# A change to a kernel

A Trainium2 kernel in Tile. Each change is traced through the code before it is run; then its result is given, and at the end why.

## The inputs

From the reference program:

~~~python
D_MODEL = 1024
BATCH = 1
SEQ = 512
DEPTH = 2
N_MIXERS = 2
N_RWKV_LAYERS = (DEPTH + 1) // 2
N_GMLP_LAYERS = DEPTH // 2
N_MEM = 256
RWKV_HEAD = 64
RWKV_HEADS = D_MODEL // RWKV_HEAD
LORA_DECAY = 64
LORA_AAA = 64
LORA_GATE = 160
GN_EPS = 64e-5
GMLP_CHUNK = 128
GMLP_WIDTH = 2 * D_MODEL
GMLP_GROUP_DIM = 128
GMLP_GROUPS = GMLP_WIDTH // GMLP_GROUP_DIM
XATTN_HEADS = 4
XATTN_HEAD_DIM = D_MODEL // XATTN_HEADS
D_FF = 2816
RMS_EPS = 1e-6
kernel_name = "rwkv7_gmlp_interleaved_macaron_memxattn"
~~~

The reference program's inputs, by name, type and shape:

~~~text
x: float32 [1, 512, 1024]
mem: float32 [1, 256, 1024]
mem_norm: float32 [1024]
mem_w_kv: float32 [1024, 2048]
ffn1_norm: float32 [2, 1024]
ffn1_w_in: float32 [2, 1024, 5632]
ffn1_w_out: float32 [2, 2816, 1024]
mix_norm: float32 [2, 1024]
xattn_norm: float32 [2, 1024]
xattn_wq: float32 [2, 1024, 1024]
xattn_wo: float32 [2, 1024, 1024]
ffn2_norm: float32 [2, 1024]
ffn2_w_in: float32 [2, 1024, 5632]
ffn2_w_out: float32 [2, 2816, 1024]
rwkv_mu: float32 [1, 6, 1024]
rwkv_w_rkv: float32 [1, 1024, 3072]
rwkv_w0: float32 [1, 1024]
rwkv_w1: float32 [1, 1024, 64]
rwkv_w2: float32 [1, 64, 1024]
rwkv_a0: float32 [1, 1024]
rwkv_a1: float32 [1, 1024, 64]
rwkv_a2: float32 [1, 64, 1024]
rwkv_g1: float32 [1, 1024, 160]
rwkv_g2: float32 [1, 160, 1024]
rwkv_k_k: float32 [1, 1024]
rwkv_k_a: float32 [1, 1024]
rwkv_r_k: float32 [1, 16, 64]
rwkv_ln_w: float32 [1, 1024]
rwkv_ln_b: float32 [1, 1024]
rwkv_w_o: float32 [1, 1024, 1024]
gmlp_w_uv: float32 [1, 1024, 4096]
gmlp_v_norm: float32 [1, 2048]
gmlp_w_s: float32 [1, 16, 128, 128]
gmlp_b_s: float32 [1, 16, 128]
gmlp_w_o: float32 [1, 2048, 1024]
final_norm: float32 [1024]
~~~

## The kernel

This version passes the check below. Parts that the changes do not touch are left out, as marked.

~~~python
import math
from contextlib import ExitStack
import numpy as np
import concourse.bass as bass
import concourse.tile as tile
from concourse import mybir
F32 = mybir.dt.float32
F32R = mybir.dt.float32r
AF = mybir.ActivationFunctionType
ALU = mybir.AluOpType
PSUM = bass.MemoryType.PSUM
DRAM = bass.MemoryType.DRAM
P = 128
C = 1024
T = 512
NT = T // P
KC = C // P
NF = 22
NMEM = 256
N_L1 = KC * 288
HID = 2048
CH = 64
NCH = T // CH
RMS_EPS = 1e-6
GN_EPS = 64e-5
DECAY = math.exp(-0.5)
MU, W0, A0, KK, KA, RK, VN = 0, 6, 7, 8, 9, 10, 11
NCOL = 13
I_ID, I_MA, I_M32, I_IND, I_SEL = 0, 128, 256, 288, 512
NCON = 640
FFN_GROUPS = (range(0, 6), range(6, 14), range(14, 22))
class Trunk:
    def __init__(self, ctx, tc, ins, out, plan):
# ... lines 34 to 38 left out
        self.const = ctx.enter_context(tc.tile_pool(name="const", bufs=1))
        self.dram = ctx.enter_context(tc.tile_pool(name="dram", bufs=1, space=DRAM))
        self.small = ctx.enter_context(tc.tile_pool(name="small", bufs=2))
        self.con = self.const.tile([P, NCON], F32, name="con")
        nc.sync.dma_start(self.con, ins["consts"])
        self.cols = self.const.tile([P, NCOL, KC], F32, name="cols")
        nc.sync.dma_start(self.cols, ins["cols"])
        self.mhalf = self.const.tile([P, 32], F32, name="mhalf")
        nc.gpsimd.memset(self.mhalf, -0.5)
        self.ident = self.con[:, I_ID : I_ID + P]
        self.kv_scr = [self.dram.tile([P, 1024], F32, name=f"kv_scr{h}") for h in range(4)]
        self.m_scr = self.dram.tile([2, P, 1024], F32, name="m_scr")
        self.mem_todo = True
        self.x_scr = self.dram.tile([NT, P, C], F32, name="x_scr")
    def pool(self, stack, name, bufs, side=None, space=None):
        kw = dict(name=name, bufs=bufs, reuse_waits="tile")
        if side:
            kw["side"] = side
        if space:
            kw["space"] = space
        return stack.enter_context(self.tc.tile_pool(**kw))
    def open_w(self, stack, raw, split):
        self.wraw = self.pool(stack, "wraw", raw)
        self.wspl = self.pool(stack, "wspl", split)
    def open_main(self, stack):
        self.psp = self.pool(stack, "psp", 8, space=PSUM)
        self.open_w(stack, 3, 5)
        self.xp = self.pool(stack, "xp", 1)
        self.actp = self.pool(stack, "actp", 2)
        self.t2 = self.pool(stack, "t2", 2)
        self.tA = self.pool(stack, "tA", 2)
        self.gp = self.pool(stack, "gp", 1)
    def psum(self):
        return self.psp.tile([P, 512], F32, tag="ps", name="ps")
    def act_tile(self, name):
        hi = self.actp.tile([P, KC, T], F32R, tag="a_hi", name=name + "_hi")
        lo = self.actp.tile([P, KC, T], F32R, tag="a_lo", name=name + "_lo")
        return hi, lo
    def split(self, hi, lo, src, eng=None):
        self.nc.scalar.copy(hi, src)
        for i in range(0, hi.shape[-1], 512) if eng is self.nc.gpsimd else ():
            s = slice(i, i + 512)
            eng.tensor_tensor(lo[:, s], src[:, s], hi[:, s].bitcast(F32), ALU.subtract)
        if eng is not self.nc.gpsimd:
            self.nc.vector.tensor_tensor(lo, src, hi.bitcast(F32), ALU.subtract)
    def wload(self, src, n=1024, eng=None):
        raw = self.wraw.tile([P, n], F32, tag="raw", name="wraw")
        self.nc.sync.dma_start(raw, src)
        hi = self.wspl.tile([P, n], F32R, tag="whi", name="whi")
        lo = self.wspl.tile([P, n], F32R, tag="wlo", name="wlo")
        self.split(hi, lo, raw, eng)
        return hi, lo
    def mm3(self, ps, l, r, start, stop):
        mm = self.nc.tensor.matmul
        mm(ps, l[0], r[0], start=start, stop=False)
        mm(ps, l[0], r[1], start=False, stop=False)
        mm(ps, l[1], r[0], start=False, stop=stop)
    def gemm_a(self, ps, w, act, n0=0, n1=T, nk=KC):
        for k in range(nk):
            self.mm3(
                ps[:, n0:n1],
                [q[:, k * P : (k + 1) * P] for q in w],
                [q[:, k, n0:n1] for q in act],
                k == 0,
                k == nk - 1,
            )
    def gemm_b(self, act, src, nch, evac, nt=NT, nbs=2, stag=0, lead=0, first=None):
        nk = 2 * nch
        for nb in range(nbs):
            ps = [self.psum() for _ in range(nt)]
            st = stag if nb == nbs - 1 else nch if lead and nb == 0 else 0
            def step(t, ch, w):
                for a in range(2):
                    k = 2 * ch + a
                    self.mm3(
                        ps[t],
                        [q[:, k, t * P : (t + 1) * P] for q in act],
                        [q[:, a * 512 : (a + 1) * 512] for q in w],
                        k == 0,
                        k == nk - 1,
                    )
# ... lines 120 to 123 left out
            ws = [self.wload(src(nb, ch)) for ch in range(nch - st, nch)]
            if first and nb == 0:
                first()
            for t in range(nt):
                for i, w in enumerate(ws):
                    step(t, nch - st + i, w)
                if self.defer and st and (nb or t >= lead - 1 or not lead):
                    self.flush(1)
                evac(t, nb, ps[t])
    def bcast_row(self, pool, row, n, tag):
        t = pool.tile([P, n], F32, tag=tag, name=tag)
        self.nc.scalar.dma_start(t, row.partition_broadcast(P))
        return t
    def sumsq(self, src, n, eps, prev=None):
        nc = self.nc
        for i in range(0, src.shape[-1], 512):
            junk = self.t2.tile([P, 512], F32, tag="t2b", name="junk")
            ss = self.small.tile([P, 1], F32, tag="ss", bufs=4, name="ss")
            nc.scalar.activation(junk, src[:, i : i + 512], AF.Square, accum_out=ss)
            ms = self.small.tile([P, 1], F32, tag="ms", bufs=8, name="ms")
            nc.vector.tensor_scalar(ms, ss, 1.0 / n, eps if prev is None else prev, ALU.mult, ALU.add)
            prev = ms
        return prev
    def rsqrt(self, ms):
        rs = self.small.tile([P, 1], F32, tag="rs", bufs=4, name="rs")
        self.nc.gpsimd.tensor_tensor(rs, ms, self.mhalf[:, 0:1], ALU.pow)
        return rs
    def rstd(self, src, n, eps):
        return self.rsqrt(self.sumsq(src, n, eps))
    def norm_t(self, src, gain, dst, ms=None, xn=None):
        nc = self.nc
        ms = self.sumsq(src, C, RMS_EPS) if ms is None else self.sumsq(src[:, 512:], C, RMS_EPS, ms)
        rs = self.rsqrt(ms)
        xn = self.tA.tile([P, 1024], F32, tag="xn", name="xn") if xn is None else xn
# ... lines 158 to 160 left out
        def transposes():
            for h in range(2):
                ps = self.psum()
                for j in range(4):
                    k = 4 * h + j
                    nc.tensor.transpose(ps[:, j * P : (j + 1) * P], xn[:, k * P : (k + 1) * P], self.ident)
                dst(h, ps.rearrange("p (k t) -> p k t", k=4))
        return transposes
    def norm_into(self, act, t, src, gain, ms=None):
        def dst(h, ps):
            sl = (slice(None), slice(4 * h, 4 * h + 4), slice(t * P, (t + 1) * P))
            self.split(act[0][sl], act[1][sl], ps)
        return self.norm_t(src, gain, dst, ms)
    def load_x(self, src):
        self.x = self.xp.tile([P, NT, C], F32, tag="x", name="x")
        for t in range(NT):
            self.nc.sync.dma_start(self.x[:, t, :], src[t])
    def begin(self, i):
# ... lines 179 to 185 left out
        if kind == "rwkv":
            self.hT = self.r1.tile([P, KC, T + 1], F32, tag="h", name="hT")
            self.nc.gpsimd.memset(self.hT[:, :, 0:1], 0.0)
            self.pre = self.r1.tile([P, N_L1 + 2 * C], F32, tag="L", name="pre")
            self.nc.scalar.dma_start(self.pre[:, :N_L1], self.ins["lora_1"])
        else:
            self.nT = self.act_tile("nT")
    def norm_next(self, i, t, ms=None):
# ... lines 194 to 196 left out
        if kind == "final":
            ms = self.sumsq(src, C, RMS_EPS) if ms is None else self.sumsq(src[:, 512:], C, RMS_EPS, ms)
            rs = self.rsqrt(ms)
            y = self.tA.tile([P, 1024], F32, tag="xn", name="y")
# ... lines 201 to 205 left out
        elif kind == "rwkv":
            nc.sync.dma_start(self.x_scr[t], src)
            def dst(h, ps):
                nc.scalar.copy(self.hT[:, 4 * h : 4 * h + 4, 1 + t * P : 1 + (t + 1) * P], ps)
            o = N_L1 + (t % 2) * C
            return self.norm_t(src, self.gain, dst, ms, self.pre[:, o : o + C])
        else:
            return self.norm_into(self.nT, t, src, self.gain, ms)
    def add_x(self, scale, final, nxt):
        def evac(t, nb, ps):
            xs = self.x[:, t, nb * 512 : (nb + 1) * 512]
            if scale == 1.0:
                self.nc.vector.tensor_tensor(xs, ps, xs, ALU.add)
            else:
                self.nc.vector.scalar_tensor_tensor(xs, ps, scale, xs, ALU.mult, ALU.add)
            if final and nb == 0:
                if t == 0:
                    self.begin(nxt)
                mss[t] = self.sumsq(xs, C, RMS_EPS)
            if final and nb == 1:
                self.defer.append(self.norm_next(nxt, t, mss[t]))
        mss = {}
        return evac
    def flush(self, n=None):
        for _ in range(len(self.defer) if n is None else n):
            self.defer.pop(0)()
    def ffn(self, l, which, nxt):
# ... lines 233 to 236 left out
        def finish(hT, j, pg, pu):
            s = self.t2.tile([P, T], F32, tag="t2a", name="silu")
            nc.scalar.activation(s, pg, AF.Silu)
            h = self.t2.tile([P, T], F32, tag="t2b", name="h")
            nc.vector.tensor_tensor(h, pu, s, ALU.mult)
            self.split(hT[0][:, j, :], hT[1][:, j, :], h)
        for gi, fs in enumerate(FFN_GROUPS):
# ... lines 244 to 257 left out
            for j in range(j0, len(fs)):
# ... lines 259 to 262 left out
                finish(hT, j, pg, pu)
                if gi == 0 and j == 3 and self.mem_todo:
                    self.mem_prep()
                elif gi == 1 and j == 1:
                    self.flush()
            last = gi == len(FFN_GROUPS) - 1
            c0 = fs[0] // 2
            self.gemm_b(
# ... lines 271 to 273 left out
                self.add_x(0.5, last, nxt),
                stag=len(fs) // 2 if last else 0,
            )
    def mem_prep(self):
        nc = self.nc
        self.mem_todo = False
        gain = self.tA.tile([P, C], F32, tag="xn", name="mgain")
        nc.scalar.dma_start(gain, self.ins["mem_norm"].partition_broadcast(P))
        for t in range(2):
            m = self.tA.tile([P, C], F32, tag="m", name="m")
            nc.scalar.dma_start(m, self.ins["mem"][t * P : (t + 1) * P, :])
            def dst(h, ps, t=t):
                o = self.t2.tile([P, 4, P], F32, tag="t2a", name="mo")
                nc.scalar.copy(o, ps)
                d = self.m_scr[h].rearrange("p (k t) -> p k t", k=4)
                nc.scalar.dma_start(d[:, :, t * P : (t + 1) * P], o)
            self.defer.append(self.norm_t(m, gain, dst, xn=m))
    def mem_load(self):
        mT = self.r1.tile([P, 2, KC, NMEM], F32R, tag="h", name="mT")
        for i in range(4):
            raw = self.wraw.tile([P, 512], F32, tag="raw", name="mraw")
            self.nc.sync.dma_start(raw, self.m_scr[i // 2][:, (i % 2) * 512 : (i % 2) * 512 + 512])
            self.split(*[mT[:, j, 2 * i : 2 * i + 2, :].rearrange("p k t -> p (k t)") for j in range(2)], raw)
        self.mT = mT[:, 0], mT[:, 1]
    def mem_k(self):
# ... lines 299 to 301 left out
        for i in range(2 * KC):
# ... lines 303 to 308 left out
            for k in range(4):
# ... lines 310 to 316 left out
                if k % 2 == 1:
                    yield
            if h == 1:
                o = self.mst.tile([P, NMEM], F32, tag="kst", name="kst")
                nc.scalar.copy(o, ps[:, :NMEM])
                nc.sync.dma_start(self.kv_scr[f // 2][:, (f % 2) * 256 : (f % 2) * 256 + 256], o)
    def mem_v(self):
# ... lines 324 to 326 left out
        for i in range(2 * KC):
# ... lines 328 to 333 left out
            for t in range(2):
                self.mm3(ps[t], [q[:, k, t * P : (t + 1) * P] for q in self.mT], w, k == 0, k == KC - 1)
                yield
            if k == KC - 1:
                for t in range(2):
                    for j in range(2):
                        o = self.mst.tile([P, 256], F32, tag="kst", name="vst")
                        nc.scalar.copy(o, ps[t][:, j * 256 : (j + 1) * 256])
                        nc.sync.dma_start(self.kv_scr[2 * nb + j][:, 512 + t * 256 : 768 + t * 256], o)
    def attn(self, l, nxt):
# ... lines 344 to 347 left out
        with ExitStack() as st:
# ... lines 349 to 364 left out
            def scores(h):
                kv[h] = self.wload(self.kv_scr[h])
                out = []
                for tp in range(2):
# ... lines 369 to 380 left out
                    mx = self.small.tile([P, 2], F32, tag="mx", name="mx")
                    nc.vector.tensor_reduce(mx, ps3, mybir.AxisListType.X, ALU.max)
                    nm = self.small.tile([P, 2], F32, tag="nm", name="nm")
                    nc.vector.tensor_scalar(nm, mx, -1.0 / 16.0, None, ALU.mult)
                    sm = self.small.tile([P, 2], F32, tag="sm", name="sm")
                    p = smp.tile([P, 2, NMEM], F32, tag="p", name="p")
# ... lines 387 to 395 left out
                    rc = self.small.tile([P, 2], F32, tag="rc", name="rc")
# ... lines 397 to 401 left out
            def values(h, p):
                ph = ptp.tile([P, 2, T], F32R, tag="ph", name="ph")
                pl = ptp.tile([P, 2, T], F32R, tag="pl", name="pl")
                for mc in range(2):
                    ps = self.psum()
                    for t in range(NT):
                        nc.tensor.transpose(
                            ps[:, t * P : (t + 1) * P], p[t // 2][:, t % 2, mc * P : (mc + 1) * P], self.ident
                        )
# ... lines 411 to 424 left out
            values(3, pend)
            self.gemm_b(oT, lambda nb, ch: wo[nb, ch], 4, self.add_x(1.0, True, nxt), stag=3)
    def gmlp(self, l, nxt):
        nc = self.nc
        ins = self.ins
        nT = self.nT
        with ExitStack() as st:
            vp = self.pool(st, "vp", 1)
            v = vp.tile([P, NT, HID], F32, name="v")
            ws = vp.tile([P, 16, P], F32, name="ws")
            bs = vp.tile([P, 16, P], F32, name="bs")
            nc.scalar.dma_start(ws, ins["gmlp_w_sT"])
            nc.scalar.dma_start(bs.rearrange("p g t -> p (g t)"), ins["gmlp_b_s"].partition_broadcast(P))
            nc.gpsimd.affine_select(
                ws, ws, pattern=[[0, 16], [1, P]], compare_op=ALU.is_ge, fill=0.0, base=0, channel_multiplier=-1
            )
            def evac_v(t, nb, ps):
                nc.scalar.activation(v[:, t, nb * 512 : (nb + 1) * 512], ps, AF.Gelu_apprx_tanh)
                if nb == 3:
                    rs = self.rstd(v[:, t, :], HID, RMS_EPS)
                    nc.vector.tensor_scalar(v[:, t, :], v[:, t, :], rs, None, ALU.mult)
            self.gemm_b(nT, lambda nb, ch: ins["gmlp_w_v"][nb, ch], 4, evac_v, nbs=4, lead=2)
            for half in range(2):
                us = self.act_tile("us")
                for j in range(8):
# ... lines 450 to 452 left out
                    u = self.t2.tile([P, T], F32, tag="t2a", name="u")
                    nc.scalar.activation(u, pu, AF.Gelu_apprx_tanh)
                    pv = self.psum()
                    for t in range(NT):
                        nc.tensor.matmul(
                            pv[:, t * P : (t + 1) * P],
                            v[:, t, g * P : (g + 1) * P],
                            ws[:, g, :],
                            start=True,
                            stop=True,
                        )
                    m = self.t2.tile([P, NT, P], F32, tag="t2b", name="m")
# ... lines 465 to 476 left out
                self.gemm_b(
# ... lines 478 to 480 left out
                    self.add_x(1.0, half == 1, nxt),
                    stag=4 if half == 1 else 0,
                )
    def rwkv(self, st):
        nc = self.nc
        r2 = self.pool(st, "r2", 1)
        self.AR = r2.tile([P, KC, NCH, P], F32, name="AR")
        self.BK = r2.tile([P, KC, NCH, P], F32, name="BK")
        self.D = r2.tile([P, KC, NCH], F32, name="D")
        self.bon = r2.tile([P, NT, 16], F32, name="bon")
        self.sg = r2.tile([P, T], F32, name="sg"), r2.tile([32, T], F32, name="sg2")
        self.TT = [r2.tile([P, 32, 64], F32, name="TT0"), None]
        self.ivp = self.pool(st, "ivp", 1)
        scp = self.pool(st, "scp", 2, side="right", space=PSUM)
        self.sc = lambda: scp.tile([P, 512], F32, tag="sc", name="sc")
# ... lines 496 to 499 left out
    def rwkv_in(self, st, prologue):
# ... lines 501 to 503 left out
        AR, BK = self.AR, self.BK
# ... lines 505 to 508 left out
        tp = self.pool(tmps, "tp", 2)
        mm = nc.tensor.matmul
        act = nc.scalar.activation
        omu = self.const.tile([P, 6, KC], F32, name="omu")
        nc.vector.tensor_scalar(omu, self.cols[:, 0:6, :], -1.0, 1.0, ALU.mult, ALU.add)
        oka = self.const.tile([P, KC], F32, name="oka")
        nc.vector.tensor_scalar(oka, self.cols[:, KA, :], -1.0, 1.0, ALU.mult, ALU.add)
        nkk = self.const.tile([P, KC], F32, name="nkk")
        nc.vector.tensor_scalar(nkk, self.cols[:, KK, :], -1.0, None, ALU.mult)
        ind = self.const.tile([P, 224], F32R, name="ind")
        nc.vector.tensor_copy(ind, self.con[:, I_IND : I_IND + 224])
        sel = self.const.tile([P, P], F32R, name="sel")
        nc.vector.tensor_copy(sel, self.con[:, I_SEL : I_SEL + P])
        c3 = lambda ap: ap.rearrange("p (c t) -> p c t", c=NCH)
        halves = (slice(0, 64), slice(64, 128))
        def xmix(m, ct):
            t1 = tp.tile([P, T], F32, tag="xm1", name="xm1")
            act(t1, hT[:, ct, 0:T], AF.Identity, scale=col(MU + m, ct))
            xm = tp.tile([P, T], F32, tag="xm2", name="xm2")
            nc.vector.scalar_tensor_tensor(
                xm, hT[:, ct, 1 : T + 1], omu[:, m, ct : ct + 1], t1, ALU.mult, ALU.add
            )
            return xm
        ep_ = self.pool(tmps, "ep_", 1)
        def tmp(tag, dt=F32):
            return ep_.tile([P, T + 1], dt, tag=tag, name=tag, bufs=1 + (tag[0] == "s"))
        with ExitStack() as sl:
            lp = self.pool(sl, "lora", 1)
            lx = self.pool(sl, "lx", 6)
            scm, twa = tmp("fe")[:, :T], tmp("em")[:, :T]
            nc.gpsimd.memset(scm, 1.0)
            nc.gpsimd.memset(c3(scm)[:, :, 0:1], 0.0)
            w2 = lp.tile([P, C], F32, name="w2")
            nc.scalar.dma_start(w2, ins["lora_2"])
            w2s = [lp.tile([P, C], F32R, name=f"w2{i}") for i in range(2)]
            self.split(*w2s, w2)
            tws = [lp.tile([P, T], F32R, name=f"tw{i}") for i in range(2)]
            w1 = self.pre[:, :N_L1].rearrange("p (k m) -> p k m", k=KC)
            pwa, pg, pg2 = [self.psum() for _ in range(3)]
            for half in range(2):
                s = slice(256 * half, 256 * half + 256)
                for ct in range(KC):
                    f = dict(start=ct == 0, stop=ct == KC - 1)
                    h = hT[:, ct, 256 * half + 1 : 256 * half + 257]
                    dx = lx.tile([P, 256], F32, tag="dx", bufs=3, name="dx")
                    nc.gpsimd.tensor_tensor(dx, hT[:, ct, s], h, ALU.subtract)
                    xw, xa, xg = [lx.tile([P, 256], F32, tag="xm", name="xm") for _ in range(3)]
                    for m, z in ((1, xw), (4, xa), (5, xg)):
                        nc.vector.scalar_tensor_tensor(z, dx, col(MU + m, ct), h, ALU.mult, ALU.add)
                    mm(pwa[0:64, s], w1[:, ct, 0:64], xw, **f)
                    mm(pwa[64:128, s], w1[:, ct, 64:128], xa, **f)
                    mm(pg[0:64, s], w1[:, ct, 128:192], xg, **f)
                    mm(pg[64:128, s], w1[:, ct, 192:256], xg, **f)
                    mm(pg2[0:32, s], w1[:, ct, 256:288], xg, **f)
                self.flush()
            act(twa[0:64], pwa[0:64, :], AF.Tanh)
            nc.vector.tensor_copy(twa[64:128], pwa[64:128, :])
            self.split(*tws, twa)
            sg, sg2 = self.sg
            act(sg, pg, AF.Sigmoid)
            act(sg2, pg2[:32, :], AF.Sigmoid)
            L = self.r1.tile([P, KC, T], F32, tag="L", name="L")
            for ct in range(KC):
                cs = slice(ct * P, ct * P + P)
                ps = self.psum()
                self.mm3(ps, [z[0:64, cs] for z in w2s], [z[0:64] for z in tws], True, True)
                s = lx.tile([P, T], F32, tag="s", bufs=2, name="s")
                act(s, ps, AF.Sigmoid, bias=col(W0, ct))
                nc.vector.tensor_tensor_scan(L[:, ct, :], scm, s, 0.0, ALU.mult, ALU.add)
                ps = self.psum()
                self.mm3(ps, [z[64:128, cs] for z in w2s], [z[64:128] for z in tws], True, True)
                act(AR[:, ct, :, 64:128], c3(ps), AF.Sigmoid, bias=col(A0, ct))
            act(self.D, L.rearrange("p k (c t) -> p k c t", c=NCH)[:, :, :, CH - 1], AF.Exp, scale=-DECAY)
        xsp = self.pool(st, "xsp", 8, side="right")
        queue, inv = [], [self.inverse(0), self.inverse(1)]
        now = [0]
        ready, ahead = [False, False], list(range(8))
        def pump(n=1):
            for _ in range(n):
                while queue:
                    if next(queue[0], 1) is None:
                        break
                    queue.pop(0)
            if inv[0] is not None:
                if ready[0] and now[0] >= 0 and next(inv[0], 1) is not None:
                    inv[0] = None
            elif inv[1] is not None and ready[1] and (ahead or self.ttp):
                ahead[:1] = []
                if next(inv[1], 1) is not None:
                    inv[1] = None
        def headsums(ps, parts, eng):
            vs, hs = {}, {}
            for i in range(6):
                if i < 4:
                    vs[i] = parts(i)
                if 0 <= i - 2 < 4:
                    l = ind[:, 32 * (5 - i) : 32 * (5 - i) + P]
                    for j, z in enumerate(hs.pop(i - 2)):
                        mm(ps, l, z, start=i == 2 and j == 0, stop=i == 5 and j == 1)
                if 0 <= i - 1 < 4:
                    hs[i - 1] = tmp("sh", F32R)[:, :T], tmp("sl", F32R)[:, :T]
                    self.split(*hs[i - 1], vs.pop(i - 1), eng)
                yield
        def post_k(nb):
            pn = acc.tile([P, 512], F32, tag="acc", name="pn")
            def part(i):
                ct = 4 * nb + i
                raw, a = AR[:, ct, :, 0:64], AR[:, ct, :, 64:128]
                sq = tmp("sq")[:, :T]
                act(c3(sq), raw, AF.Square, scale=col(KK, ct))
                fe, em = tmp("fe")[:, :T], tmp("em")[:, :T]
                act(em, L[:, ct, :], AF.Exp, scale=DECAY)
                act(c3(fe), a, AF.Identity, scale=col(KA, ct), bias=oka[:, ct : ct + 1])
                nc.vector.tensor_tensor(fe, fe, em, ALU.mult)
                nc.gpsimd.tensor_tensor(a, a, c3(em), ALU.mult)
                for par, rows in enumerate(halves):
                    ko = 64 - 64 * par
                    eng = nc.gpsimd if par else nc.vector
                    eng.tensor_tensor(BK[rows, ct, :, ko : ko + 64], raw[rows], c3(fe[rows]), ALU.mult)
                return sq
            yield from headsums(pn, part, nc.vector)
            n1 = tmp("sq")[:, :T]
            nc.vector.tensor_scalar(n1, pn, 1e-24, None, ALU.max)
            n2 = tmp("fe")[:, :T]
            nc.vector.transpose(n2, n1)
            n3 = tmp("em")[:, :T]
            nc.gpsimd.memset(n3, 0.0)
            b3 = lambda ap: ap.rearrange("p (b h) -> p b h", b=16)[:, :, 0:2]
            yield
            act(b3(n2), b3(n2), AF.Sqrt)
            nc.vector.reciprocal(b3(n3), b3(n2))
            yield
            n4 = tmp("sq")[:, :T]
            nc.vector.transpose(n4, n3)
            ih = tmp("sh", F32R)[:, :T]
            il = tmp("sl", F32R)[:, :T]
            self.split(ih, il, n4)
            yield
            yield
            for i in range(4):
                ct = 4 * nb + i
                rs = slice(32 * i, 32 * i + 32)
                ps = sc()
                mm(ps, sel[rs], ih[rs], start=True, stop=False)
                mm(ps, sel[rs], il[rs], start=False, stop=True)
                ep = tmp("em")
                act(ep[:, 1:], L[:, ct, :], AF.Exp, scale=-DECAY)
                nc.gpsimd.memset(c3(ep[:, 0:T])[:, :, 0:1], 1.0)
                kn = tmp("fe")[:, :T]
                raw, a = AR[:, ct, :, 0:64], AR[:, ct, :, 64:128]
                nc.vector.scalar_tensor_tensor(c3(kn), raw, nkk[:, ct : ct + 1], c3(ps), ALU.mult, ALU.mult)
                nc.gpsimd.tensor_tensor(raw, c3(kn), c3(ep[:, 0:T]), ALU.mult)
                for par, rows in enumerate(halves):
                    bo = 64 * par
                    nc.vector.scalar_tensor_tensor(
                        BK[rows, ct, :, bo : bo + 64], a[rows], -1.0, c3(kn[rows]), ALU.mult, ALU.mult
                    )
                yield
            ready[nb] = True
        def post_r(nb):
            pb = acc.tile([P, 512], F32, tag="acc", name="pb")
            def part(i):
                ct = 4 * nb + i
                ep = tmp("em")[:, :T]
                act(ep, L[:, ct, :], AF.Exp, scale=-DECAY)
                r = AR[:, ct, :, 64:128]
                nc.vector.tensor_tensor(r, r, c3(ep), ALU.mult)
                q = tmp("sq")[:, :T]
                for par, rows in enumerate(halves):
                    ko = 64 - 64 * par
                    nc.vector.scalar_tensor_tensor(
                        c3(q[rows]),
                        r[rows],
                        self.cols[rows, RK, ct : ct + 1],
                        BK[rows, ct, :, ko : ko + 64],
                        ALU.mult,
                        ALU.mult,
                    )
                return q
            yield from headsums(pb, part, nc.gpsimd)
            bs = tmp("sq")[:, :T]
            nc.vector.tensor_copy(bs, pb)
            yield
            ps = sc()
            for t in range(NT):
                nc.tensor.transpose(ps[:, t * P : (t + 1) * P], bs[:, t * P : (t + 1) * P], self.ident)
            nc.vector.tensor_copy(
                self.bon[:, :, 8 * nb : 8 * nb + 8].rearrange("p t (i h) -> p t i h", i=4),
                ps.rearrange("p (t i h) -> p t i h", t=NT, i=4)[:, :, :, 0:2],
            )
        def evac_k(nb, f, ps):
            nc.scalar.copy(AR[:, 4 * nb + f, :, 0:64], c3(ps))
            if f == 3:
                queue.append(post_k(nb))
        def evac_r(nb, f, ps):
            if f == 0:
                while not ready[nb]:
                    pump()
            nc.scalar.copy(AR[:, 4 * nb + f, :, 64:128], c3(ps))
            if f == 3:
                queue.append(post_r(nb))
        def evac_v(nb, t, ps):
            if nb == 0 and t == 0:
                while queue:
                    pump()
                tmps.close()
                self.v = self.r1.tile([P, NT, C], F32, tag="L", name="v")
            nc.scalar.copy(self.v[:, t, nb * 512 : (nb + 1) * 512], ps)
            if nb == 0 and t == 3:
                queue.append(prologue())
        projs = ((2, 1, evac_k), (0, 0, evac_r), (3, 2, evac_v))
        steps = [(p, nb, k) for p in range(3) for nb in range(2) for k in range(KC)]
        xs, ws = {}, {}
        def prepare(i):
            if i >= len(steps):
                return
            p, nb, k = steps[i]
            m, wi, _ = projs[p]
            ws[i] = self.wload(ins["rwkv_w_rkv"][wi, nb, k // 2][:, (k % 2) * 512 : (k % 2) * 512 + 512], 512, nc.gpsimd if p == 2 or (p == 1 and k % 9 == 1) else nc.vector)
            if nb == 0:
                xm = xmix(m, k)
                xh = xsp.tile([P, 2, T], F32R, tag="xs", name="xs")
                nc.scalar.copy(xh[:, 0], xm)
                nc.gpsimd.tensor_tensor(xh[:, 1], xm, xh[:, 0].bitcast(F32), ALU.subtract)
                xs[p, k] = xh[:, 0], xh[:, 1]
        prepare(0)
        prepare(1)
        for i, (p, nb, k) in enumerate(steps):
            if k == 0:
                ps = [self.psum() for _ in range(4)]
            x, w = xs[p, k], ws.pop(i)
            for f in range(4):
                fs = slice(f * P, (f + 1) * P)
                if p == 2:
                    self.mm3(ps[f], [z[:, fs] for z in x], w, k == 0, k == KC - 1)
                else:
                    self.mm3(ps[f], [z[:, fs] for z in w], x, k == 0, k == KC - 1)
            prepare(i + 2)
            now[0] = i
            pump()
            pump()
            if k == KC - 1:
                for f in range(4):
                    projs[p][2](nb, f, ps[f])
        while queue or inv[0] is not None:
            pump()
        return inv[1] or iter(())
    def inverse(self, q):
        nc = self.nc
        AR, BK, ivp = self.AR, self.BK, self.ivp
        sc = lambda: self.sc()
        rows = (slice(0, 64), slice(64, 128))
        m32 = self.con[:, I_M32 : I_M32 + 32]
        MD = ivp.tile([P, 32, 32], F32, tag="MD", name="MD")
        LT = ivp.tile([P, 32, 32], F32, tag="LT", name="LT")
        for k in range(4):
            ct = 4 * q + k
            ps = sc().rearrange("p (h t) -> p h t", h=8)
            for c in range(NCH):
                for par in range(2):
                    r0 = 64 * par
                    nc.tensor.matmul(
                        ps[r0 : r0 + 32, c, :],
                        BK[rows[par], ct, c, r0 : r0 + 32],
                        AR[rows[par], ct, c, 0:64],
                        start=True,
                        stop=True,
                    )
                    nc.tensor.matmul(
                        ps[r0 + 32 : r0 + 64, c, 0:32],
                        BK[rows[par], ct, c, r0 + 32 : r0 + 64],
                        AR[rows[par], ct, c, 32:64],
                        start=True,
                        stop=True,
                    )
            hs = slice(8 * k, 8 * k + 8)
            nc.vector.tensor_tensor(
                MD[:, hs, :], ps[:, :, 0:32], m32.unsqueeze(1).to_broadcast([P, 8, 32]), ALU.mult
            )
            for r0 in (0, 64):
                nc.scalar.copy(LT[r0 : r0 + 32, hs, :], ps[r0 : r0 + 32, :, 32:64])
            yield
        M2 = ivp.tile([P, 32, 32], F32, tag="M2", name="M2")
        nc.vector.transpose(M2, MD.rearrange("p h t -> p t h"))
        X = ivp.tile([P, 32, 32], F32, tag="X", name="X")
        nc.gpsimd.memset(X, 0.0)
        nc.gpsimd.memset(X.rearrange("p t s -> p (t s)")[:, 0:1024:33], 1.0)
        nc.vector.tensor_copy(X[:, 1:32, 0:1], M2[:, 1:32, 0:1])
        work = 0
        for s in range(1, 31):
            n = 31 - s
            tmp = ivp.tile([P, 256], F32, tag="tmp", name="tmp")
            tv = tmp[:, : n * (s + 1)].rearrange("p (t j) -> p t j", t=n)
            nc.vector.tensor_tensor(
                tv,
                M2[:, s + 1 : 32, s : s + 1].to_broadcast([P, n, s + 1]),
                X[:, s : s + 1, 0 : s + 1].to_broadcast([P, n, s + 1]),
                ALU.mult,
            )
            xs = X[:, s + 1 : 32, 0 : s + 1]
            nc.vector.tensor_tensor(xs, xs, tv, ALU.add)
            work += n * (s + 1) + 64
            if work > 380:
                work = 0
                yield
        if self.TT[q] is None:
            self.TT[q] = self.ttp.tile([P, 32, 64], F32, name="TT1")
        TT = self.TT[q]
        A2 = ivp.tile([P, 32, 32], F32, tag="MD", name="A2")
        H = ivp.tile([P, 32, 32], F32, tag="M2", name="H")
        nc.vector.transpose(A2.rearrange("p h s -> p s h"), X.rearrange("p t s -> p s t"))
        yield
        XT = ivp.tile([P, 32, 32], F32, tag="M2", name="XT")
        nc.vector.transpose(XT.rearrange("p h t -> p t h"), X)
        yield
        for r0 in (0, 64):
            r1 = r0 + 32
            nc.scalar.copy(TT[r0 : r0 + 32, :, 0:32], XT[r0 : r0 + 32])
            nc.scalar.copy(TT[r1 : r1 + 32, :, 32:64], XT[r1 : r1 + 32])
            nc.gpsimd.memset(TT[r1 : r1 + 32, :, 0:32], 0.0)
        yield
        for step in range(2):
            for b in range(4):
                ps = sc().rearrange("p (h t) -> p h t", h=16)
                hs = slice(8 * b, 8 * b + 8)
                for h in range(8 * b, 8 * b + 8):
                    for r0 in (0, 64):
                        r1 = r0 + 32
                        if step == 0:
                            o, l, r = ps[r1 : r1 + 32, h % 8, :], LT[r0:r1, h, :], A2[r0:r1, h, :]
                        else:
                            o, l, r = ps[r0:r1, h % 8, :], H[r1 : r1 + 32, h, :], TT[r1 : r1 + 32, h, 32:64]
                        nc.tensor.matmul(o, l, r, start=True, stop=True)
                for r0 in (0, 64):
                    r1 = r0 + 32
                    if step == 0:
                        nc.scalar.copy(H[r1 : r1 + 32, hs, :], ps[r1 : r1 + 32, 0:8])
                    else:
                        nc.scalar.copy(TT[r0:r1, hs, 32:64], ps[r0:r1, 0:8])
                yield
    def rwkv_scan(self, st):
        nc, ins = self.nc, self.ins
        AR, BK, D = self.AR, self.BK, self.D
        sg, sg2 = self.sg
        sc = self.sc
        rows = (slice(0, 64), slice(64, 128))
        mm = nc.tensor.matmul
        cof = lambda q: slice(4 * q, 4 * q + 4)
        def load_par(q):
            p4 = c1.tile([P, 4, 512], F32, tag="par", name="par")
            hs = slice(512 * q, 512 * q + 512)
            for i, k in enumerate(("rwkv_ln_w", "rwkv_ln_b")):
                nc.scalar.dma_start(p4[:, i], ins[k][hs].partition_broadcast(P))
            nc.scalar.dma_start(p4[:, 2], ins["rwkv_g2"][0:P, hs])
            nc.scalar.dma_start(p4[:32, 3], ins["rwkv_g2"][P:160, hs])
            return p4
        def load_v(n):
            q, c = divmod(n, NCH)
            t, tr = c // 2, slice((c % 2) * 64, (c % 2) * 64 + 64)
            SV = cps[n % 2].tile([P, 2, 4, 64], F32, tag="SV", name="SV")
            AV = cps[n % 2].tile([P, 2, 4, 64], F32, tag="AV", name="AV")
            vv = self.v[tr, t, 512 * q : 512 * q + 512].rearrange("p (k a i) -> p a k i", k=4, a=2)
            for par in range(2):
                nc.sync.dma_start(SV[rows[1 - par], par], vv[:, par])
                nc.sync.dma_start(AV[rows[1 - par], par], vv[:, par])
                if c == 0:
                    nc.gpsimd.memset(SV[rows[par], par], 0.0)
            return SV, AV
        def new_m(n):
            return cps[n % 2].tile([P, 2, 4, P], F32, tag="M", name="M")
        def score(n, M, par):
            q, c = divmod(n, NCH)
            ps = sc().rearrange("p (k j) -> p k j", k=4)
            for i in range(4):
                ct = 4 * q + i
                mm(ps[:, i], BK[rows[par], ct, c, :], AR[rows[par], ct, c, :], start=True, stop=True)
            mA = self.con[:, I_MA : I_MA + P].unsqueeze(1).to_broadcast([P, 4, P])
            nc.vector.tensor_tensor(M[:, par], ps, mA, ALU.mult)
            nc.scalar.copy(M[rows[par], par, :, 0:64], AR[rows[par], cof(q), c, 0:64])
            nc.scalar.copy(rz[n % 2][rows[par], par], AR[rows[par], cof(q), c, 64:128])
        def decayed(n):
            q, c = divmod(n, NCH)
            b = BK[:, cof(q), c, :]
            nc.gpsimd.tensor_tensor(b, b, D[:, cof(q), c : c + 1].to_broadcast([P, 4, P]), ALU.mult)
        def turned(n):
            q, c = divmod(n, NCH)
            ps = sc()
            for i in range(4):
                nc.tensor.transpose(ps[:, i * P : (i + 1) * P], BK[:, 4 * q + i, c, :], self.ident)
            BT = cps[n % 2].tile([P, 4, P], F32, tag="BT", name="BT")
            nc.scalar.copy(BT.rearrange("p k j -> p (k j)"), ps)
            return BT
        def gate(t, q, p4):
# ... lines 902 to 904 left out
            v3 = v.rearrange("p (h i) -> p h i", h=8)
            nc.gpsimd.tensor_tensor(
                v3, v3, self.bon[:, t, 8 * q : 8 * q + 8].unsqueeze(2).to_broadcast([P, 8, 64]), ALU.mult
            )
            nc.gpsimd.tensor_tensor(v, v, lnb, ALU.add)
            yield
            ps = sc()
            mm(ps, sg[:, t * P : (t + 1) * P], g2a, start=True, stop=False)
            mm(ps, sg2[:, t * P : (t + 1) * P], g2b[:32], start=False, stop=True)
            yield
            gw = c1.tile([P, 512], F32, tag="gw", name="gw")
            nc.vector.tensor_tensor(gw, ps, lnw, ALU.mult)
            nc.vector.tensor_tensor(v, v, ps, ALU.mult)
            gws[t, q] = gw
        def epilogue(t, q, py):
            y3 = py.rearrange("p (h i) -> p h i", h=8)
            bc = lambda ap: ap.unsqueeze(2).to_broadcast([P, 8, 64])
            small = lambda tag: self.small.tile([P, 8], F32, tag=tag, name=tag)
# ... lines 923 to 926 left out
            nc.vector.tensor_scalar(mn, s1, 1.0 / 64, None, ALU.mult)
            yield
            f = c1.tile([P, 512], F32, tag="yc", name="yc")
            yc = f.rearrange("p (h i) -> p h i", h=8)
            nc.vector.tensor_tensor(yc, y3, bc(mn), ALU.subtract)
            sq = c1.tile([P, 512], F32, tag="sq", name="sq")
            nc.scalar.activation(sq, f, AF.Square)
            yield
            s2 = small("g3")
            nc.vector.tensor_reduce(s2, sq.rearrange("p (h i) -> p h i", h=8), mybir.AxisListType.X, ALU.add)
            vr = small("g4")
            nc.vector.tensor_scalar(vr, s2, 1.0 / 64, GN_EPS, ALU.mult, ALU.add)
            rs = small("g5")
            nc.gpsimd.tensor_tensor(rs, vr, self.mhalf[:, 0:8], ALU.pow)
            nc.vector.tensor_tensor(f, f, gws.pop((t, q)), ALU.mult)
            yield
            nc.vector.tensor_tensor(yc, yc, bc(rs), ALU.mult)
            nc.vector.tensor_tensor(v, v, f, ALU.add)
        def prologue():
            nonlocal cur, M, BT
            new_set()
            yield
            cur = load_v(0)
            M = new_m(0)
            yield
            score(0, M, 0)
            yield
            score(0, M, 1)
            decayed(0)
            yield
            self.mem_load()
            yield
            BT = turned(0)
            yield
        def new_set():
            cps.append(self.pool(st, f"cp{len(cps)}", 1))
            rz.append(cps[-1].tile([P, 2, 4, 64], F32, name="rz"))
            nc.gpsimd.memset(rz[-1], 0.0)
        cps, rz = [], []
        cur = M = BT = None
# ... lines 967 to 976 left out
        def sm():
            return smp.tile([P, 2, 64], F32, tag="sm", name="sm")
        fill = self.mem_k()
        side, gates, gws = [], [], {}
        def pump():
            for s in side, gates:
                if s and next(s[0], 1) is not None:
                    s.pop(0)
            next(inv1, None)
        p4 = load_par(0)
        S0D = None
        py = None
        for n in range(2 * NCH):
# ... lines 990 to 997 left out
            SV, AV = cur
            tt = self.TT[q]
            nx = None if end else load_v(n + 1)
            nm = None if end else new_m(n + 1)
            es = []
            for s in range(2):
                p1 = sm()
                for i in range(2):
                    for par in range(2):
                        k = 2 * s + i
                        mm(p1[rows[par], i, :], M[:, par, k, 0:64], SV[:, par, k, :], start=True, stop=True)
                e1 = cq.tile([P, 2, 64], F32, tag="e1", bufs=3, name="e1")
                if s:
                    nc.scalar.copy(e1, p1)
                else:
                    nc.vector.tensor_copy(e1, p1)
                es.append(e1)
            if not end:
                score(n + 1, nm, 0)
            next(fill, None)
            pump()
            for s in range(2):
                p2 = sm()
                for i in range(2):
                    for par in range(2):
                        r = rows[par]
                        mm(p2[r, i, :], tt[r, (2 * s + i) * NCH + c, :], es[s][r, i, :], start=True, stop=True)
                cs = slice(2 * s, 2 * s + 2)
                nc.vector.tensor_copy(AV[rows[0], 0, cs, :], p2[rows[0]])
                nc.scalar.copy(AV[rows[1], 1, cs, :], p2[rows[1]])
            if not end:
                score(n + 1, nm, 1)
                if c + 2 != NCH:
                    decayed(n + 1)
            next(fill, None)
            pump()
            if not last:
                S1D = cq.tile([P, 4, 64], F32, tag="S0D", name="S0D")
                for s in range(2):
                    cs = slice(2 * s, 2 * s + 2)
                    p3 = sm()
                    for i in range(2):
                        for par in range(2):
                            k = 2 * s + i
                            mm(
                                p3[rows[par], i, :],
                                BT[:, k, 64 * par : 64 * par + 64],
                                AV[:, par, k, :],
                                start=True,
                                stop=True,
                            )
                    for par in range(2):
                        r = rows[par]
                        dst = nx[0][r, par, cs, :]
                        if S0D is None:
                            nc.vector.tensor_copy(dst, p3[r])
                        else:
                            nc.vector.tensor_tensor(dst, p3[r], S0D[r, cs, :], ALU.add)
                if c + 2 < NCH:
                    for par in range(2):
                        r = rows[par]
                        nc.gpsimd.tensor_tensor(
                            S1D[r],
                            nx[0][r, par],
# ... lines 1062 to 1064 left out
                S0D = S1D
            else:
                S0D = None
            next(fill, None)
            pump()
            if c % 2 == 0:
                gates.append(gate(c // 2, q, p4))
                py = yp.tile([P, 512], F32, tag="y", name="y")
            t0 = (c % 2) * 64
            for i in range(4):
                for par in range(2):
                    o = py[t0 : t0 + 64, (2 * i + par) * 64 : (2 * i + par) * 64 + 64]
                    mm(o, rz[n % 2][:, par, i, :], SV[:, par, i, :], start=True, stop=False)
                    mm(o, M[:, par, i, 64:128], AV[:, par, i, :], start=False, stop=True)
            if c % 2 == 1:
                side.append(epilogue(c // 2, q, py))
# ... lines 1081 to 1084 left out
            if not end and c + 2 != NCH:
                BT = turned(n + 1)
            next(fill, None)
            pump()
            cur, M = nx, nm
# ... lines 1090 to 1093 left out
    def rwkv_out(self, nxt):
        nc = self.nc
        yT = self.act_tile("yT")
        def turn(t):
            def go():
                for h in range(2):
                    ps = self.psum()
                    for j in range(4):
                        k = 4 * h + j
                        nc.tensor.transpose(ps[:, j * P : (j + 1) * P], self.v[:, t, k * P : (k + 1) * P], self.ident)
                    sl = (slice(None), slice(4 * h, 4 * h + 4), slice(t * P, (t + 1) * P))
                    self.split(yT[0][sl], yT[1][sl], ps.rearrange("p (k t) -> p k t", k=4))
            return go
        self.defer = [turn(t) for t in range(NT)]
        self.flush(2)
        self.gemm_b(
            yT,
            lambda nb, ch: self.ins["rwkv_w_o"][nb, ch],
            4,
            self.add_x(1.0, True, nxt),
            stag=4,
            lead=1,
# ... lines 1116 to 1146 left out
PLAN = [
# ... lines 1148 to 1157 left out
def _consts():
    p = np.arange(P)[:, None]
    c = np.zeros((P, NCON), np.float32)
    c[:, I_ID : I_ID + P] = np.eye(P)
    t = np.arange(64)[None, :]
    c[:, I_MA : I_MA + 64] = (p % 64) < t
    c[:, I_MA + 64 : I_MA + 128] = (p % 64) <= t
    c[:, I_M32 : I_M32 + 32] = (p % 32) < t[:, :32]
    for par in range(2):
        c[64 * par : 64 * par + 64, I_IND + 96 + par] = 1
        c[par::32, I_SEL + 64 * par : I_SEL + 64 * par + 64] = 1
    return c
# ... lines 1170 to 1172 left out
    def a_type(w):
        k, n = w.shape[-2] // P, w.shape[-1] // P
        w = w.reshape(*w.shape[:-2], k, P, n, P)
        d = w.ndim
        w = w.transpose(*range(d - 4), d - 2, d - 3, d - 4, d - 1)
        return cc(w.reshape(*w.shape[:-2], k * P))
    def b_type(w):
        k, n = w.shape[-2] // 256, w.shape[-1] // 512
        w = w.reshape(*w.shape[:-2], k, 2, P, n, 512)
        d = w.ndim
        w = w.transpose(*range(d - 5), d - 2, d - 5, d - 3, d - 4, d - 1)
        return cc(w.reshape(*w.shape[:-2], 1024))
# ... lines 1185 to 1232 left out
def build(tc, ins, out, plan=PLAN):
    with ExitStack() as ctx:
        Trunk(ctx, tc, ins, out, plan).run()
def kernel(**inputs):
# ... lines 1237 to 1240 left out
    for name, a in _layout(inputs).items():
        arrays[f"in_{name}_dram"] = a
        args[name] = nc.dram_tensor(
            f"in_{name}_dram", a.shape, mybir.dt.from_np(a.dtype), kind="ExternalInput"
        ).ap()
    out = nc.dram_tensor("out_0_dram", (T, C), F32, kind="ExternalOutput").ap()
# ... lines 1247 to 1251 left out
~~~

## The check

Each version is built for the chip and then run in the instruction-level simulator with its race detector on. The run must end, and the outputs must be finite and agree with the reference within bounds. A version can fail by a data race, a semaphore race, a deadlock, NaN or inf, wrong values, a read of memory that it has not written, or a refusal by the build. The simulator fills memory that was never written with NaN and refuses most reads of bytes that still belong to an earlier tile. Tile gives a tile its slot at its first write; tiles of one tag take their slots in the order in which the code first writes them, while other ready work may be reordered; a deadlock over slots is found when the kernel is built.

## Change 1, to the kernel above

~~~diff
--- before.py
+++ after.py
@@ -590,7 +590,7 @@
                         break
                     queue.pop(0)
             if inv[0] is not None:
-                if ready[0] and now[0] >= 0 and next(inv[0], 1) is not None:
+                if ready[0] and now[0] >= 20 and next(inv[0], 1) is not None:
                     inv[0] = None
             elif inv[1] is not None and ready[1] and (ahead or self.ttp):
                 ahead[:1] = []
@@ -619,7 +619,7 @@
                 fe, em = tmp("fe")[:, :T], tmp("em")[:, :T]
                 act(em, L[:, ct, :], AF.Exp, scale=DECAY)
                 act(c3(fe), a, AF.Identity, scale=col(KA, ct), bias=oka[:, ct : ct + 1])
-                nc.vector.tensor_tensor(fe, fe, em, ALU.mult)
+                (nc.gpsimd if nb else nc.vector).tensor_tensor(fe, fe, em, ALU.mult)
                 nc.gpsimd.tensor_tensor(a, a, c3(em), ALU.mult)
                 for par, rows in enumerate(halves):
                     ko = 64 - 64 * par
@@ -672,7 +672,7 @@
                 ep = tmp("em")[:, :T]
                 act(ep, L[:, ct, :], AF.Exp, scale=-DECAY)
                 r = AR[:, ct, :, 64:128]
-                nc.vector.tensor_tensor(r, r, c3(ep), ALU.mult)
+                nc.gpsimd.tensor_tensor(r, r, c3(ep), ALU.mult)
                 q = tmp("sq")[:, :T]
                 for par, rows in enumerate(halves):
                     ko = 64 - 64 * par
@@ -765,22 +765,11 @@
             ct = 4 * q + k
             ps = sc().rearrange("p (h t) -> p h t", h=8)
             for c in range(NCH):
-                for par in range(2):
-                    r0 = 64 * par
-                    nc.tensor.matmul(
-                        ps[r0 : r0 + 32, c, :],
-                        BK[rows[par], ct, c, r0 : r0 + 32],
-                        AR[rows[par], ct, c, 0:64],
-                        start=True,
-                        stop=True,
-                    )
-                    nc.tensor.matmul(
-                        ps[r0 + 32 : r0 + 64, c, 0:32],
-                        BK[rows[par], ct, c, r0 + 32 : r0 + 64],
-                        AR[rows[par], ct, c, 32:64],
-                        start=True,
-                        stop=True,
-                    )
+                for r in rows:
+                    b = BK[r, ct, c, r.start : r.stop]
+                    nc.tensor.matmul(ps[r, c, :], b, AR[r, ct, c, 0:64], start=True, stop=True)
+                if c == 3:
+                    yield
             hs = slice(8 * k, 8 * k + 8)
             nc.vector.tensor_tensor(
                 MD[:, hs, :], ps[:, :, 0:32], m32.unsqueeze(1).to_broadcast([P, 8, 32]), ALU.mult
~~~

### Trace

1. Diff, hunk by hunk.
 a. `pump` in `rwkv_in`: `now[0] >= 0` becomes `now[0] >= 20`. It delays `inverse(0)` and through it `inverse(1)`. It affects ivp tags MD, LT, M2, X, tmp, and PSUM tag `sc` (2 slots).
 b. `post_k`: `fe = fe * em` goes to gpsimd when `nb` is 1. It touches tags fe and em.
 c. `post_r`: `r = r * c3(ep)` goes to gpsimd. It touches AR columns 64:128 and tag em.
 d. `inverse`: four matmuls per chunk become two with 64 output rows and 64 columns, and a `yield` is added after `c == 3` while `ps` is open. It touches the `sc` bank, BK and AR.

2. Hunk a: can the threshold leave something unfinished? There are 48 steps with two pumps each. `post_k(0)` is queued after i=7. Its yields are 6 in `headsums`, 4 before the last loop and 4 in it, 14 in all, so `ready[0]` is set on call 15, at i=15. `post_k(1)` starts at i=16 and sets `ready[1]` at i=23. `evac_r` at i=23 needs `ready[0]` and at i=31 needs `ready[1]`. Both are already true, and its wait loop depends on the queue only, not on `inv`. The final loop `while queue or inv[0] is not None` runs with `now[0]` = 47, so it can end. No hang.

3. Length of `inverse` now. Score stage: 4 k × 2 yields = 8. In the substitution loop `work` passes 380 at s = 3, 5, 7, ..., 25 (12 times); at s=27 it is 199+176 = 375, no yield; at s=28 it is 526, the 13th. Then 3 more and 8 for the two block steps: 32 yields, 33 calls. From i=20 that ends at the first pump of i=36. `inverse(1)` begins in the second pump of i=36, and `ahead` gives it 8 calls: 36b, 37a, 37b, 38a, 38b, 39a, 39b, 40a. `inverse(1)` does not open its ivp tiles before `inverse(0)` is exhausted.

4. Can the early budget carry `inverse(1)` to `self.ttp.tile` before `ttp` exists? Eight calls end exactly at the second yield of k=3, in the score stage. The allocation comes after the substitution loop, which needs `self.ttp` to be reached. Closed by `(ahead or self.ttp)`.

5. Does the new yield, with `ps` open, exhaust the two `sc` slots? For q=0 the score calls run from 20a to 23b. `post_k(1)` reaches its `ps = sc()` loop on calls 11 to 14, at 21a, 21b, 22a and 22b. Each call finishes its own bank use before yielding, and one queue step falls between the two halves of `inverse`. At 21b: `inverse` holds one slot, `post_k` takes the other, whose previous tile has had all its readers written. Two live tiles at most.
 For q=1: `post_r(1)` is queued after i=31 and takes 8 calls, ending at 35b, before `inverse(1)` starts. The prologue is queued after i=39, and its 40a call only makes `new_set`. `inverse(1)` has no half-filled bank when the scan starts, where `gate` keeps an `sc` tile over a yield. No slot cycle appears. Parts of the scan setup are left out, but this does not lean on them.

6. Does the delay expose the inputs of `inverse(0)` to a later writer? It reads BK and AR columns 0:64. `post_r` writes AR 64:128 and only reads BK. `evac_k` writes 0:64 only for its own nb before `post_k`. `decayed(0)` changes BK of q=0 in the prologue, at 42a or later, after the scores of q=0 were issued at 20 to 23. Ordering follows the code order of accesses to the tile. Closed.

7. Hunk b: `fe` and `em` are `[P, 512]` float32 SBUF views written by ScalarE just before. The Trainium skill only forbids GpSimd from PSUM. The next GpSimd instruction, `a * em`, reads a, not fe; the par=1 product reads `fe[rows]` on partitions 64:128, the same cores' partitions as wrote them, and Tile supplies the semaphores. Legal.

8. Hunk c: `r` is AR in SBUF, `ep` is SBUF. The following vector op reads r across engines under Tile's dependency tracking. Legal, same arithmetic.

9. Hunk d, legality. For r = 64:128: `b = BK[64:128, ct, c, 64:128]` is K=64, M=64; moving is AR `[64, 64]`; output is `ps[64:128, c, :]`, 64 × 64. Start partitions are 0 and 64 for both operands and output. `ps` has 8 × 64 = 512 float32, one bank. All groups are single start/stop matmuls, so cleared written-bits hurt nothing, also over the yield.

10. Hunk d, content. Let G[s, t] = B_s · A_t for one head and chunk, s on the output partition. Before, for par 0:
 rows 0:32 hold G[0:32, 0:64] in columns 0:64;
 rows 32:64 hold, in columns 0:32, the product with `AR[..., 32:64]`, which is G[32:64, 32:64].
 The second output was deliberately packed into columns 0:32. Now rows 32:64 receive G[32:64, 0:64] unshifted, so columns 0:32 hold G[32:64, 0:32].

11. Do the readers follow the new layout? The unchanged context line reads `MD[:, hs, :], ps[:, :, 0:32], m32...` over all 128 partitions. For partitions 0:32 and 64:96 that is the first diagonal block, still right. For partitions 32:64 and 96:128 it is now the lower off-diagonal block. Example: partition 33, column 5 formerly held G[33, 37]; it now holds G[33, 5]. The mask `c[:, I_M32...] = (p % 32) < t` gives 1 < 5, so the value is kept. LT reads `ps[r0 : r0 + 32, :, 32:64]`, which is G[0:32, 32:64], unchanged and right.

12. Could the wrong block be harmless? G[33, 5] pairs a later B with an earlier A and is not zero: BK carries exp(+DECAY·L) at s=33 and AR exp(−DECAY·L) at t=5, so it is even amplified. M2, X and then `TT[r1 : r1 + 32, :, 32:64]` take it. Step 1 multiplies H by that block too, so the upper right block is also wrong. The scan uses `tt` in `mm(p2[r, i, :], tt[r, ...], es[s]...)` for each head and chunk, writes AV and feeds the state and y. Nothing recomputes it.

13. Finite or not? Masked distances s − t are 1 to 31, so entries grow at most by exp(0.607·σ·31), and the recurrence compounds them. With moderate decay they stay finite; with σ near 0.5 throughout, the 31-step recurrence could overflow. The inputs that set W0 are not printed, so this stays possible, not certain.

14. Weighing. The schedule change, engine moves and open bank hold. The second diagonal block of every triangular inverse is certainly taken from the wrong columns. No ordering, unwritten read or build rule is hit. The forecast is wrong values, with overflow to inf or NaN the next likely form.

Verdict before the run: it gives wrong values (chance of passing: 2 in 100).

### Result

The version produced NaN or inf.

~~~text
NonfiniteError: tmp_4186 has 4 nonfinite elements, 0.01220703125%
~~~

## Trying a fix

Steps 10 to 13 found this: `tmp_4186` is the `[P, 256]` `tmp` of the substitution, and its 4 nonfinite elements of 32768 are the printed 0.01220703125%. Rows 32:64 and 96:128 must reach `MD` from columns 32:64; the `LT` read is already right.

~~~diff
--- before.py
+++ after.py
@@ -772,7 +772,9 @@
                     yield
             hs = slice(8 * k, 8 * k + 8)
-            nc.vector.tensor_tensor(
-                MD[:, hs, :], ps[:, :, 0:32], m32.unsqueeze(1).to_broadcast([P, 8, 32]), ALU.mult
-            )
+            for i in range(4):
+                r, o = slice(32 * i, 32 * i + 32), 32 * (i % 2)
+                nc.vector.tensor_tensor(
+                    MD[r, hs, :], ps[r, :, o : o + 32], m32[r].unsqueeze(1).to_broadcast([32, 8, 32]), ALU.mult
+                )
             for r0 in (0, 64):
                 nc.scalar.copy(LT[r0 : r0 + 32, hs, :], ps[r0 : r0 + 32, :, 32:64])
~~~

Each 32-row group now reads its own diagonal block, so the kept entries have s < t, where the two exponentials decay, and `MD` holds its former values. The four reads stay in one quadrant each, cover all of `MD`, and add no tile or yield. The remaining risk is an ordering fault among the moved GpSimd products, such as the `fe` read that starts at partition 64, which the overflow may have hidden. Chance of passing: 90 in 100.

The patched version passed the check.

The run confirms the block fix: the values agree, and the check reported no fault behind the overflow. The patched version was not run on a chip. It cures the fault and keeps all four hunks, none tested alone. It gives up one vector read per `k`, now four. Packing the second block into columns 0:32 again would mend it too, but needs its own matmul, so it takes the merge back. "where the two exponentials decay" fails at t = s + 1: the shifted `ep` leaves a factor of 1.

## Why change 1 failed

The rule is plain arithmetic in the code: each 32-row group must be read at its own diagonal block, and the second block needs A columns 32:64. Before the change, a separate matmul with `AR[rows[par], ct, c, 32:64]` packed that block into columns 0:32, where the single read expected it. A chip computing the same products gets a wrong inverse too, whether or not it overflows.

The trace in hindsight. Steps 10 to 12 found the wrong block. Steps 13 and 14 ranked the symptoms wrongly: "With moderate decay they stay finite" was asserted without multiplying the chain. A full chain of 31 wrongly kept entries gathers 33·31 − 31 = 992 decay terms, at σ = 0.5 about 301 in the exponent before the dot products change it, while float32 ends near 88.7. A σ well below 0.5 could still overflow. That tile is also written before any output exists, and the check rejects nonfinite values on the way.

Step 13's growth is short by one decay term. `ep[:, 0:T]` is shifted, so distance 31 gives 32 terms. Step 12 makes the same slip: A at t=5 carries the exponential of L at position 4.

Step 7's "the same cores' partitions as wrote them" is false. The Q7 cores are counted from the start partition of the operand, so in the product on partitions 64:128 other cores read `fe` than wrote it in the 128-partition instruction. Only a wait or an explicit drain between the two would order them. The check of the patched version reported nothing on that pair. That does not prove the move of `fe` safe on a chip. Step 7's "only forbids GpSimd from PSUM" is false as well: the Trainium skill, in "GPSIMD Engine Reference", also warns that consecutive Pool instructions are not a barrier between the Q7 cores.

Step 6 puts `decayed(0)` at 42a or later. It is the prologue's fourth call, 41b. The score reads at 20 to 23 still precede it, so the conclusion stands.

To carry over. When merged matmuls replace a packed block layout, compare every reader's columns with the new contents. If a wrongly read block carries growing exponentials into a recurrence, multiply the growth over the whole chain before choosing between wrong values and overflow.
